# A change to a kernel

A Trainium2 kernel in raw Bass. Each change is traced through the code before it is run; then its result is given, and at the end why.

## The inputs

From the reference program:

~~~python
D_MODEL = 2048
BATCH = 1
SEQ = 256
DEPTH = 1
GLA_HEADS = 4
GLA_DK = (D_MODEL // 2) // GLA_HEADS
GLA_DV = D_MODEL // GLA_HEADS
GLA_GATE_RANK = 16
GLA_GATE_NORMALIZER = 16.0
GLA_CHUNK = 64
MLA_HEADS = 16
MLA_Q_RANK = D_MODEL // 4
MLA_KV_RANK = 512
MLA_NOPE = 128
MLA_ROPE = 64
MLA_V = 128
ROPE_THETA = 10000.0
Q_BLOCK = 128
FFN_HIDDEN = ((8 * D_MODEL // 3 + 255) // 256) * 256
NORM_EPS = 1e-6
N_MOD = 6
IN_WIDTHS = (GLA_HEADS * GLA_DK, GLA_HEADS * GLA_DK, GLA_HEADS * GLA_DV, GLA_HEADS * GLA_DV,
             GLA_GATE_RANK, MLA_Q_RANK, MLA_KV_RANK, MLA_ROPE, D_MODEL, D_MODEL)
IN_TOTAL = sum(IN_WIDTHS)
DEPTH_2 = 2
MEM_LEN = 256
HEAD_DIM = 128
MIX_W = D_MODEL
MEM_HEADS = 4
MEM_W = MEM_HEADS * HEAD_DIM
POOL_W = MIX_W - MEM_W
POOL_WINDOWS = (2, 4, 8, 16)
POOL_GROUPS = len(POOL_WINDOWS)
POOL_GC = POOL_W // POOL_GROUPS
NSA_W = MIX_W - MEM_W
NSA_HEADS = NSA_W // HEAD_DIM
NSA_KV_HEADS = 4
NSA_GROUP = NSA_HEADS // NSA_KV_HEADS
CMP_LEN = 32
def setup_inputs(seed=0):
    out = dict(first_inputs(seed))
    for name, value in second_inputs(seed + 1).items():
        if name != "x":
            out[name + "_2"] = value
    return out
def setup_inputs(seed=0):
    import zlib
    import numpy as np
    out = dict(_drawn_inputs(seed))
    spreads = {}
    factors = {'norm_mix_g': 8.0,
     'gla_onorm_g': 8.0,
     'mla_q_norm_g': 8.0,
     'mla_kv_norm_g': 8.0,
     'norm_ffn_g': 8.0,
     'mem_norm_g_2': 8.0,
     'a_pool_scale_2': 2.737,
     'kv_norm_g_2': 8.0,
     'cmp_pe_2': 4.339}
    for name, (base, spread) in spreads.items():
        noise = np.random.default_rng([zlib.crc32(name.encode()), seed]).standard_normal(out[name].shape)
        drawn = base * np.exp(spread * noise) if base else spread * noise
        out[name] = __import__('jax').numpy.asarray(drawn.astype(out[name].dtype))
    for name, factor in factors.items():
        out[name] = (out[name] * factor).astype(out[name].dtype)
    return out
~~~

## The kernel

This version passes the check below. Parts that the changes do not touch are left out, as marked.

~~~python
import math
from contextlib import ExitStack
import numpy as np
import concourse.bass as bass
from concourse import mybir
F32 = mybir.dt.float32
F32R = mybir.dt.float32r
I32 = mybir.dt.int32
ALU = mybir.AluOpType
ACT = mybir.ActivationFunctionType
AX = mybir.AxisListType
P = 128
S = 256
TT = S // P
D = 2048
DC = D // P
NT = 512
BLK = NT // P
EPS = 1e-6
GLA_H, GLA_DK, GLA_DV, RANK = 4, 256, 512, 16
LEVELS = 7
MLA_H, NOPE, ROPE, QR, KVR = 16, 128, 64, 512, 512
HALF_H = MLA_H // 2
FFN = 5632
FFN_PARTS = (6, 5)
MEM_H, HD = 4, 128
POOL_W, POOL_G, POOL_GC = 1536, 4, 384
NSA_H, NSA_G = 12, 4
CMP_LEN, CMP_STRIDE, CMP_HID = 32, 16, 256
NCMP = (S - CMP_LEN) // CMP_STRIDE + 1
# ... lines 31 to 61 left out
def constants():
# ... lines 63 to 65 left out
        at, w = CONST[name]
# ... lines 67 to 94 left out
    g[:, 0, LEVELS] = (s > i) / 16.0
    g[:, 1, LEVELS] = (s <= i) / 16.0
# ... lines 97 to 125 stand in the diff
             Product("pool_w", 4, 1, kc=3, width=POOL_GC), Product("pool_out", 4, 4),
             Product("nsa_kc", 1, 4), Product("nsa_vc", 1, 4),
# ... lines 128 to 133 left out
             Product("nsa_q", 3, 4), Product("nsa_gl", 1, 1, kc=16, width=P),
             Product("nsa_zq", 3, 4), Product("nsa_qm", 1, 4), Product("nsa_zm", 1, 4),
# ... lines 136 to 142 stand in the diff
LANDED = []
KIND = []
BEFORE = {"split": [0], "plain": [0], "ada": [0]}
_in_slot = [0] * 4
_p = _s = _t = _a = 0
# ... lines 148 to 154 stand in the diff
        for _kind, _is in (("split", _g.split and not _ada), ("plain", not _ada), ("ada", _ada)):
            BEFORE[_kind].append(BEFORE[_kind][-1] + _is)
    if _g.mode != "A":
# ... lines 158 to 164 stand in the diff
    _g.first_ahead = _i > 0 and PRODUCTS[_i - 1].ahead
    _g.precut = len(CUT_IN_NORM[_g.name][1]) if _g.name in CUT_IN_NORM else int(_g.first_ahead)
    G[_g.name] = _g
ADA_TILES = _a
class Norm:
    def __init__(self, name, n, split=True, sums="pairs"):
        self.name, self.n, self.split, self.sums = name, n, split, sums
NORMS = [Norm("mem0", DC), Norm("mem1", DC, sums="shared"), Norm("mix", DC), Norm("gla", DC, split=False, sums="heads"),
         Norm("cq", QR // P), Norm("ckv", KVR // P), Norm("ffn", DC, sums="tiles"),
         Norm("final1", DC, split=False, sums="tiles"), Norm("pool", DC), Norm("kv", DC, sums="tiles"),
         Norm("nsa", DC, sums="shared"), Norm("final2", DC, split=False, sums="tiles")]
N = {}
_a = _c = _k = _m = _pt = _pl = 0
for _g in NORMS:
    _g.k, _g.a0, _g.m0, _g.part0, _g.c0, _g.plain0 = _k, _a, _m, _pt, _c, _pl
# ... lines 180 to 182 left out
    _pt += 3 * (_g.sums == "tiles")
    _c += _g.n * _g.split
    _pl += _g.n * (not _g.split)
    N[_g.name] = _g
ROPES = [("mla_kr", 1), ("mla_q0", BLK), ("mla_q1", BLK), ("nsa_ks", BLK), ("nsa_kw", BLK), ("cmp_k", 1), ("nsa_q", NSA_H)]
ROPE0 = {}
_a = 0
# ... lines 190 to 196 stand in the diff
    if _g.name in STEPS:
        STEP0[_g.name] = _a
# ... lines 199 to 201 left out
class Steps:
    def __init__(self, eng, sem):
        self.eng, self.sem, self.n = eng, sem, 0
    def wait(self, ins):
        self.n += 1
        ins.then_inc(self.sem, 1)
        self.eng.wait_ge(self.sem, self.n)
def program(nc, A, out):
    with ExitStack() as ctx:
        def sem(name):
            return ctx.enter_context(nc.semaphore(name))
        base = (nc.sbuf_base + 63) // 64 * 64
        arena = ctx.enter_context(nc.sbuf_tensor("arena", [P, (nc.sbuf_usable_end - base - 64) // 4], F32))
        KB = 1024
        RAW, WHI, WLO, XB, HB, OB, BIG, SMALL = (k * KB for k in (0, 32, 48, 64, 80, 112, 144, 192))
        def at(name, off, shape, dt=F32):
            return nc.alloc_sbuf_tensor_at(name, shape, dt, offset=base + off)
# ... lines 219 to 238 left out
        gla_v = at("gla_v", BIG + 16 * KB, [P, TT, D])
        log_a = at("log_a", BIG + 32 * KB, [P, TT, GLA_H * GLA_DK])
# ... lines 241 to 248 stand in the diff
        gk_t = at("gk_t", BIG + 46 * KB + 512, [P, S])
        gla_sq = at("gla_sq", OB + 12 * KB, [P, GLA_H, BLK * S])
# ... lines 251 to 253 left out
        gate_b = at("gate_b", BIG, [P, DC, S])
        cq = at("cq", OB, [P, BLK, S])
        ckv = at("ckv", OB + 4 * KB, [P, BLK, S])
# ... lines 257 to 271 left out
        o_tmp = at("o_tmp", OB, [P, 2, BLK * S])
# ... lines 273 to 286 left out
        kc = at("kc", BIG, [P, NSA_G, S])
# ... lines 288 to 311 left out
        mod = keep("mod", [P, 6 * DC])
# ... lines 313 to 322 left out
        ada_acc = [probs_t[:, i, :] for i in range(2)]
# ... lines 324 to 327 left out
        misc_ps = [ctx.enter_context(nc.psum_tensor(f"misc_ps{i}", [P, 1024], F32)) for i in range(2)]
        bank = [misc_ps[i // 2][:, (i % 2) * 512:(i % 2 + 1) * 512] for i in range(4)]
# ... lines 330 to 332 left out
        def vec(name, i=0, n=1):
            a, _ = VECTORS[name]
            return cols[:, a + i:a + i + n]
        ident, ones = cst("ident"), cst("ones")
# ... lines 337 to 339 left out
        SCRATCH, SOURCE, DEST, GAIN = {}, {}, {}, {}
        SHIFT = {"mix": mod[:, 0:DC], "ffn": mod[:, 3 * DC:4 * DC]}
        RSTD = {"mix": rstd_mix}
        SQUARES = {"ffn": (sq_o, part_o), "final1": (sq_o, part_o), "kv": (sq_h, part_h), "final2": (sq_h, part_h)}
# ... lines 344 to 360 left out
        landed = [sem(f"landed{i}") for i in range(4)]
        cut_hi = sem("cut_hi")
        cut_lo = sem("cut_lo")
        piece_done = sem("piece_done")
        taken = [sem(f"taken{i}") for i in range(2)]
        silu_ready = sem("silu_ready")
        ada_step = sem("ada_step")
        ada_done = sem("ada_done")
        ada_sum = sem("ada_sum")
        tile_step = sem("tile_step")
        act_step, dve_step = sem("act_step"), sem("dve_step")
        ld_const, ld_vec, ld_x, ld_mem = sem("ld_const"), sem("ld_vec"), sem("ld_x"), sem("ld_mem")
        ld_pos, ld_gla, ld_gk = sem("ld_pos"), sem("ld_gla"), sem("ld_gk")
        ld_mkv, st_mkv, st_out = sem("ld_mkv"), sem("st_mkv"), sem("st_out")
        vec_turned, vec_ready, c_ready = sem("vec_turned"), sem("vec_ready"), sem("c_ready")
        turned = sem("turned")
        turn_out = [sem(f"turn_out{i}") for i in range(2)]
        nm_sq, nm_acc, nm_var, nm_std = sem("nm_sq"), sem("nm_acc"), sem("nm_var"), sem("nm_std")
        nm_part = sem("nm_part")
# ... lines 380 to 385 stand in the diff
        at_s, at_masked, at_max, at_exp = sem("at_s"), sem("at_masked"), sem("at_max"), sem("at_exp")
        at_p, at_t, at_pt, at_o, at_fin = (sem(f"at_{n}") for n in ("p", "t", "pt", "o", "fin"))
        pl_t, pl_hi, pl_lo = sem("pl_t"), sem("pl_hi"), sem("pl_lo")
        zp_sum, zp_hi, zp_ready = sem("zp_sum"), sem("zp_hi"), sem("zp_ready")
        hid_turned, hid_ready = sem("hid_turned"), sem("hid_ready")
# ... lines 391 to 394 left out
        ada_w, w_out = rows(A["ada_w"][0]), rows(A["w_out"][0])
        gla_wo, mla_wo = rows(A["gla_wo"][0]), rows(A["mla_wo"][0])
        wuq = A["mla_wuq"][0].rearrange("(c p) (h e) -> p c h e", p=P, e=NOPE + ROPE)
        wukv = A["mla_wukv"][0].rearrange("(c p) (h e) -> p c h e", p=P, e=2 * P)
        ffn_in, ffn_down = rows(A["ffn_w_in"][0]), rows(A["ffn_w_down"][0])
# ... lines 400 to 462 left out
        def per(i, n):
            return 0 if isinstance(i, int) and i == 0 else i * n
        def all_taken(eng, g):
            for b in range(2):
                n = (g.t1 - b + 1) // 2
                if n:
                    eng.wait_ge(taken[b], n)
        def tile_is_done(eng, g, i, tb):
            eng.wait_ge(piece_done, g.p0 + (tb + 1) * g.kp + per(i, g.body * g.kp))
        def last_taken(eng, g, i, tb):
# ... lines 473 to 481 stand in the diff
            unit = dict(nk=nk, scale=HD ** -0.5, add=None, mul=None, gate=None, z=None, first=True, last=True,
                        q=slice(tt * P, tt * P + P), apart=apart,
# ... lines 484 to 486 left out
        def mla_units(hf):
            def unit(h, tt):
# ... lines 489 to 492 left out
                return pair_unit(h, tt, nk, scores, lambda h: [mla_v[:, j, h * P:(h + 1) * P] for j in range(tt + 1)],
                                 scale=(NOPE + ROPE) ** -0.5, add=cst("causal")[:, 2 * P - nk:2 * P],
# ... lines 495 to 534 left out
        def _(sp):
# ... lines 536 to 538 left out
            for name, (at0, w) in VECTORS.items():
# ... lines 540 to 543 left out
                done = 0
                while done < w:
                    r, t = (at0 + done) % P, (at0 + done) // P
                    n = min(P - r, w - done)
                    sp.dma_start(vec_rows[r:r + n, t, :], v[done:done + n]).then_inc(ld_vec, 16)
# ... lines 549 to 551 left out
            sp.dma_start(mem_rows[:], mem_in.rearrange("(t p) d -> p t d", p=P)).then_inc(ld_mem, 16)
# ... lines 553 to 559 stand in the diff
                    if later:
                        sp.wait_ge(s_, max(BEFORE[kind][r - 3] * now, BEFORE[kind][r1 - 3] - n) + per(i, n))
# ... lines 562 to 571 stand in the diff
                    for tb in range(g.body):
                        for q in range(g.kp):
                            free_slot(g, i, ring(g, tb, q))
                            if g.mode == "A":
                                load_ada(g, i, tb, q)
                                continue
                            slot = ring(g, tb, q) % 4
                            src = SRC[name](i, tb, g, q)
                            dst = w_raw[slot][:, 0:g.kc * g.width].rearrange("p (c n) -> p c n", c=g.kc)
                            parts = [(dst, src)]
                            if len(src.shape) == 4:
                                dst = dst.rearrange("p c (h e) -> p c h e", h=src.shape[2])
                                parts = [(dst[:, c], src[:, c]) for c in range(g.kc)]
                            elif name == "mla_kr":
                                parts = [(dst[:, :, k * ROPE:(k + 1) * ROPE], src) for k in range(2)]
# ... lines 587 to 605 stand in the diff
                for name in ("mla_qn", "mla_qr", "mla_k", "mla_v"):
# ... lines 607 to 641 left out
        def _(pe):
            def mm(o, l, r, start, stop):
                return nc.tensor.matmul(o, l, r, start=start, stop=stop, skip_group_check=True)
            def product(name, x_hi, x_lo=None, ready=(), chunk_ready=None, between=()):
# ... lines 646 to 648 left out
                for i, _ in turns(pe, g):
                    for tb in range(g.body):
# ... lines 651 to 654 left out
                        for q in range(g.kp):
# ... lines 656 to 666 left out
                            for c in range(g.kc):
# ... lines 668 to 672 left out
                                for a, (wi, xx) in enumerate(passes):
# ... lines 674 to 688 left out
                                    else:
                                        for gg in range(NSA_G):
                                            last = mm(ps[0:NCMP, gg * HD:(gg + 1) * HD],
                                                      xk[:, gg * NCMP:(gg + 1) * NCMP], w[wi][:, c, :],
# ... lines 693 to 706 stand in the diff
            def norm(name):
                n = N[name]
                if n.sums == "pairs":
                    for j in range(n.n // 2):
                        pe.wait_ge(nm_sq, n.a0 + j + 1)
                        if j == 0 and n.k:
                            pe.wait_ge(nm_var, n.k)
                        for e in range(2):
                            last = mm(bank[0][:, 0:S], ones, SCRATCH[name][0][:, j % 2, e * S:(e + 1) * S],
                                      j == 0 and e == 0, j == n.n // 2 - 1 and e == 1)
                        last.then_inc(nm_acc, 1)
                elif n.sums == "tiles":
                    sq, part = SQUARES[name]
                    pe.wait_ge(nm_var, n.k)
                    for t in range(3):
                        pe.wait_ge(nm_part, n.part0 + t + 1)
                        mm(bank[0][:, 0:S], ones, part[:, t, :], t == 0, False)
                    pe.wait_ge(nm_sq, n.a0 + 4)
                    for c in range(3 * BLK, DC):
                        last = mm(bank[0][:, 0:S], ones, sq[:, c, :], False, c == DC - 1)
                    last.then_inc(nm_acc, 1)
# ... lines 728 to 808 left out
            done = lambda n: [(nm_lo, N[n].c0 + N[n].n)]
# ... lines 810 to 814 left out
            product("mem_v1", *h_mem)
# ... lines 816 to 836 stand in the diff
                for c in range(2):
                    last = mm(misc_ps[e % 2][:, c * 512:(c + 1) * 512],
# ... lines 839 to 882 left out
            for b in range(2):
                pe.wait_ge(taken[b], (G["gla_g"].t1 - b + 1) // 2)
# ... lines 885 to 892 stand in the diff
            rotate("mla_kr", cst("rot_mla"), [k_rope[:, :]])
# ... lines 894 to 973 left out
        def _(act):
            own = Steps(act, act_step)
            f = nc.scalar.activation
            def cut(g, i, s_, p, r):
                act.wait_ge(landed[r % 4], LANDED[r] + per(i, 16 * g.body * g.slots // 4))
                if s_ >= 2:
# ... lines 980 to 986 stand in the diff
                        if norm_ == name and c == chunk and not (e == 0 and G[product_].first_ahead):
                            cut_first(G[product_], e)
            def product(name, take=None, flat=False, between=()):
                g, between = G[name], iter(between)
                if g.split and not g.precut:
                    cut_first(g, 0)
                for i, last in turns(act, g, peel_last=g.split and not g.ahead, peel_first=g.precut > 1, flat=flat):
                    for tb in range(g.body):
                        if g.split:
                            for q in range(1, g.kp + 1):
# ... lines 997 to 1003 stand in the diff
                            tile_is_done(act, g, i, tb)
                            take(i, tb, g, ps, tk)
            def copy_to(dst, func=ACT.Copy, scale=1.0, pre=()):
                def take(i, tb, g, ps, tk):
                    for s_, v_ in pre:
                        if tb == 0:
                            act.wait_ge(s_, v_)
                    d = dst(i, tb, g)
                    n = int(np.prod(d.shape[1:]))
                    src = ps[0:d.shape[0], 0:n]
                    if len(d.shape) == 3:
                        src = src.rearrange("p (a b) -> p a b", a=d.shape[1])
                    elif len(d.shape) == 4:
                        src = src.rearrange("p (a b c) -> p a b c", a=d.shape[1], b=d.shape[2])
                    f(d, src, func, scale=scale).then_inc(tk, 1)
                return take
            def chunks(t):
                return lambda i, tb, g: t[:, bass.ds(per(i, g.body * BLK) + tb * BLK, BLK), :]
            def columns(t):
                return lambda i, tb, g: t[:, :, bass.ds(per(i, g.body * NT) + tb * NT, NT)]
            def norm(name):
                sums(name)
                apply(name)
# ... lines 1027 to 1102 left out
            for li in range(2):
# ... lines 1104 to 1109 left out
                    sums("mix")
                product(f"mem_v{li}", copy_to(lambda i, tb, g, li=li: mem_v_out[:, li]))
# ... lines 1112 to 1127 stand in the diff
                    if e >= 2:
                        act.wait_ge(gl_qk, e - 1)
                    if e < 2:
                        act.wait_ge(ld_gk, 32)
# ... lines 1132 to 1145 left out
            def silu_g(i, tb, g, ps, tk):
                if tb == 0:
                    act.wait_ge(gl_red, 2 * GLA_H)
                f(gla_tmp[:, tb % 2, :], ps[:], ACT.Silu).then_inc(silu_ready, 1)
            product("gla_g", silu_g, flat=True)
            product("gate_a", copy_to(chunks(merged), ACT.Sigmoid))
# ... lines 1152 to 1160 stand in the diff
                free = [(piece_done, G["gate_b"].p1)] if hf == 0 else [(at_o, U0["mla0"] + len(UNITS["mla0"]))]
# ... lines 1162 to 1225 left out
        def _(dve):
            v = nc.vector
            own = Steps(dve, dve_step)
            def f32(t):
                return t.bitcast(F32)
            def cut(g, i, s_, p, r):
                dve.wait_ge(cut_hi, s_ + 1 + per(i, g.body * g.kp))
# ... lines 1233 to 1243 stand in the diff
            def product(name, take=None, flat=False, between=()):
                g, between = G[name], iter(between)
                if g.split and not g.precut:
                    cut_first(g, 0)
                for i, last in turns(dve, g, peel_last=g.split and not g.ahead, peel_first=g.precut > 1, flat=flat):
# ... lines 1249 to 1280 stand in the diff
                    else:
                        ins.then_inc(ada_done, 1)
            def take_mod(a0, a1):
                dve.wait_ge(ada_sum, a1)
                m = slice(BLK * a0, BLK * a1)
                own.wait(v.tensor_tensor(mod[:, m], bank[3][:, m], vec("ada_b", 0, 6 * DC)[:, m], ALU.add))
            def gain(name, k, part):
                own.wait(v.scalar_tensor_tensor(gain_eff[:, k, :], mod[:, part * DC:(part + 1) * DC], 1.0,
                                                vec(name, 0, DC), ALU.add, ALU.mult))
            def step(i, tb, g, j, ins):
                ins.then_inc(tile_step, 1)
                k = STEPS[g.name]
                dve.wait_ge(tile_step, STEP0[g.name] + k * tb + j + 1 + per(i, k * g.body))
            def in_chunks(t, n=BLK):
                return t.rearrange("p (a b) -> p a b", a=n)
# ... lines 1296 to 1300 left out
            def norm(name):
                sums(name)
                apply(name)
# ... lines 1304 to 1390 left out
                            ins = v.tensor_scalar(p, sc, u["scale"], None, ALU.mult)
                        else:
                            ins = v.scalar_tensor_tensor(p, sc, u["scale"], both(u["add"]), ALU.mult, ALU.add)
# ... lines 1394 to 1406 left out
                            own.wait(v.tensor_tensor(rg, r, u["gate"], ALU.mult))
# ... lines 1408 to 1458 left out
            for tb in range(G["ada1"].tiles):
                for q in range(4):
                    ada_piece(G["ada1"], 0, tb, q)
# ... lines 1462 to 1476 stand in the diff
                    dve.wait_ge(gl_att, e - 1)
                dve.wait_ge(gl_ex, e + 1)
# ... lines 1479 to 1518 left out
            def gla_merge(i, tb, g, ps, tk):
                tile_is_done(dve, g, i, tb)
                m = some(merged, i, tb, g)
                v.tensor_tensor(m, m, in_chunks(ps[:]), ALU.mult).then_inc(tk, 1)
            all_taken(dve, G["gate_a"])
# ... lines 1524 to 1534 stand in the diff
            for hf in range(2):
                product(f"mla_qn{hf}")
# ... lines 1537 to 1541 left out
            def both_merge(i, tb, g, ps, tk):
# ... lines 1543 to 1545 left out
                step(i, tb, g, 0, v.tensor_tensor(t, in_chunks(ps[:]), some(gate_b, i, tb, g), ALU.mult))
                step(i, tb, g, 1, v.tensor_tensor(t, t, some(merged, i, tb, g), ALU.add))
# ... lines 1548 to 1554 stand in the diff
                    if t:
                        dve.wait_ge(nm_sq, N[squared].a0 + t)
                        sq, sums_ = SQUARES[squared]
                        v.tensor_reduce(sums_[:, t - 1, :], sq[:, (t - 1) * BLK:t * BLK, :].rearrange("p c n -> p n c"),
                                        AX.X, ALU.add).then_inc(nm_part, 1)
                def add(i, tb, g, ps, tk):
                    tile_is_done(dve, g, i, tb)
                    xx = some(x, i, tb, g)
# ... lines 1563 to 1576 stand in the diff
                if g.name == "ffn_in1":
                    dve.wait_ge(piece_done, G["ffn_down0"].p1)
                tile_is_done(dve, g, i, tb)
                dve.wait_ge(taken[g.t0 % 2], (g.t0 + tb - 1) // 2 + 1 + per(i, g.body // 2))
# ... lines 1581 to 1583 left out
                s0 = STEP0[g.name] + k * (tb // 2)
# ... lines 1585 to 1588 left out
                v.tensor_copy(hi, in_chunks(t)).then_inc(tile_step, 1)
                dve.wait_ge(tile_step, s0 + 2 + per(i, k * n))
# ... lines 1591 to 1597 stand in the diff
            all_taken(dve, G["pool_u"])
            bufs = (run_a, run_b)
            def double(j):
                src, d, sh, c0 = (bufs[(j - 1) % 2] if j else u_t), bufs[j % 2], 2 ** j, 3 * j
# ... lines 1602 to 1622 left out
            def pool_take(i, tb, g, ps, tk):
# ... lines 1624 to 1627 left out
                scale = cols[:, a:a + 3].unsqueeze(2).broadcast_to([P, 3, S])
# ... lines 1629 to 1632 left out
            dve.wait_ge(pl_lo, 1)
# ... lines 1634 to 1640 stand in the diff
                    if n_:
# ... lines 1642 to 1644 left out
                for gg in range(NSA_G):
                    pe_ = vec("cmp_pe_2", n_ * CMP_LEN + 16 * a, 16).unsqueeze(2).broadcast_to([P, 16, NCMP])
                    ins = v.tensor_tensor(z_pe[:, 16 * a:16 * a + 16, gg * NCMP:(gg + 1) * NCMP], z[:, :, gg, :],
# ... lines 1648 to 1678 left out
            v.tensor_copy(gates[:], bank[3][:, 0:TT * 3 * NSA_H].rearrange("p (a b) -> p a b", a=TT)).then_inc(gates_ready, 1)
            product("nsa_qm")
            product("nsa_zm")
# ... lines 1682 to 1688 stand in the diff
IN_NAMES = ("x", "c", "positions", "ada_w", "ada_b", "norm_mix_g", "w_in", "gla_gk_w", "gla_gk_b", "gla_onorm_g",
# ... lines 1690 to 1693 left out
def kernel(**inputs):
# ... lines 1695 to 1697 left out
    const, gla_const = constants()
# ... lines 1699 to 1701 left out
    A = {name[3:]: nc.dram_tensor(name, a.shape, mybir.dt.from_np(a.dtype), kind="ExternalInput").ap()
         for name, a in arrays.items()}
# ... lines 1704 to 1707 left out
~~~

## The check

Each version is built for the chip and then run in the instruction-level simulator with its race detector on. The run must end, and the outputs must be finite and agree with the reference within bounds. A version can fail by a data race, a semaphore race, a deadlock, NaN or inf, wrong values, a read of memory that it has not written, or a refusal by the build. The simulator fills memory that was never written with NaN and refuses most reads of bytes that still belong to an earlier tile.

## Change 1, to the kernel above

~~~diff
--- before.py
+++ after.py
@@ -97,29 +97,30 @@
     g[:, 2, LEVELS] = s == i
     return c, g.reshape(P, GLA_CONST_W)
 class Product:
-    def __init__(self, name, tiles, kp, kc=4, width=NT, split=True, mode="T", dmas=1, rider=False):
+    def __init__(self, name, tiles, kp, kc=4, width=NT, split=True, mode="T", dmas=1, rider=0):
         self.name, self.tiles, self.kp, self.kc, self.width = name, tiles, kp, kc, width
         self.split, self.mode, self.dmas, self.rider = split, mode, dmas, rider
-        self.slots = kp * (2 if rider and mode != "A" else 1)
+        self.slots = kp + (kp // rider if rider and mode != "A" else 0)
         for b in (2, 4):
             if (b * kp) % 4 == 0 and tiles % b == 0:
                 break
         self.body, self.turns = (b, tiles // b) if tiles % b == 0 and (b * kp) % 4 == 0 and mode != "A" else (tiles, 1)
-PRODUCTS = [Product("ada0", 3, 4, split=False, mode="A", rider=True),
-            Product("mem_k0", 1, 4, rider=True), Product("mem_v0", 1, 4, mode="N", rider=True),
-            Product("mem_k1", 1, 4, rider=True), Product("mem_v1", 1, 4, mode="N", rider=True),
-            Product("ada1", 1, 4, split=False, mode="A", rider=True),
-            Product("gla_q", 2, 4), Product("gla_k", 2, 4), Product("gla_v", 4, 4, mode="N"),
-            Product("gla_gk", 1, 1, kc=16, width=P),
-            Product("gla_g", 4, 4, rider=True), Product("gate_a", 4, 4, rider=True),
-            Product("gla_wo", 4, 4, rider=True),
+    def ada_tiles(self, n):
+        return n // self.rider if self.rider else 0
+PRODUCTS = [Product("ada0", 3, 4, split=False, mode="A", rider=1),
+            Product("mem_k0", 1, 4, rider=1), Product("mem_v0", 1, 4, mode="N", rider=1),
+            Product("mem_k1", 1, 4, rider=1), Product("mem_v1", 1, 4, mode="N", rider=1),
+            Product("ada1", 1, 4, split=False, mode="A", rider=1),
+            Product("gla_q", 2, 4, rider=2), Product("gla_gk", 1, 1, kc=16, width=P), Product("gla_k", 2, 4, rider=2), Product("gla_v", 4, 4, mode="N", rider=2),
+            Product("gla_g", 4, 4, rider=2), Product("gate_a", 4, 4, rider=2),
+            Product("gla_wo", 4, 4, rider=2),
             Product("mla_cq", 1, 4), Product("mla_ckv", 1, 4),
             Product("mla_kr", 1, 1, kc=16, width=P, dmas=2),
-            Product("gate_b", 4, 4, rider=True)]
+            Product("gate_b", 4, 4, rider=2)]
 for _h in range(2):
     PRODUCTS += [Product(f"mla_qn{_h}", 2, 1, dmas=4), Product(f"mla_qr{_h}", 1, 1, dmas=4),
                  Product(f"mla_k{_h}", 2, 1, dmas=4), Product(f"mla_v{_h}", 2, 1, mode="N", dmas=4)]
-PRODUCTS += [Product("mla_wo", 4, 4), Product("w_out", 4, 4)]
+PRODUCTS += [Product("mla_wo", 4, 4, rider=2), Product("w_out", 4, 4, rider=2)]
 for _h, _n in enumerate(FFN_PARTS):
     PRODUCTS += [Product(f"ffn_in{_h}", 2 * _n, 4), Product(f"ffn_down{_h}", 4, _n)]
 PRODUCTS += [Product("pool_u", 3, 4), Product("pool_zu", 3, 4), Product("pool_qm", 1, 4), Product("pool_zm", 1, 4),
@@ -136,7 +137,7 @@
              Product("nsa_out", 4, 4)]
 AT_START = {0: -1, 1: -1, 2: 9, 3: 13}
 CUT_IN_NORM = {"mem_k1": ("mem1", {0: -1, 1: -1, 2: 7, 3: 12}), "gla_q": ("mix", {0: 1, 1: 4, 2: 9, 3: 13}),
-               "gla_g": ("gla", {0: -1, 1: -1}), "gate_b": ("cq", {0: -1, 1: -1}),
+               "gla_g": ("gla", {0: -1, 1: -1}), "gate_b": ("ckv", {0: -1, 1: -1}),
                "ffn_in0": ("ffn", AT_START), "pool_u": ("pool", AT_START), "nsa_kc": ("kv", AT_START),
                "nsa_q": ("nsa", {0: 0, 1: 2, 2: 9, 3: 13})}
 G = {}
@@ -148,7 +149,7 @@
 for _i, _g in enumerate(PRODUCTS):
     _g.r0, _g.p0, _g.s0, _g.t0, _g.a0 = len(LANDED), _p, _s, _t, _a
     for _k in range(_g.tiles * _g.slots):
-        _ada = _g.mode == "A" or (_g.rider and _k % 2 == 1)
+        _ada = _g.mode == "A" or (_g.rider > 0 and _k % (_g.rider + 1) == _g.rider)
         _in_slot[len(LANDED) % 4] += 16 * (1 if _ada else _g.dmas)
         LANDED.append(_in_slot[len(LANDED) % 4])
         KIND.append("ada" if _ada else "split" if _g.split else "plain")
@@ -158,7 +159,7 @@
         _p += _g.tiles * _g.kp
         _s += _g.tiles * _g.kp * _g.split
         _t += _g.tiles
-    _a += _g.tiles * _g.rider
+    _a += _g.ada_tiles(_g.tiles)
     _g.p1, _g.t1 = _p, _t
     _next = PRODUCTS[_i + 1] if _i + 1 < len(PRODUCTS) else None
     _g.ahead = bool(_g.split and _next and _next.split and (_g.turns == 1 or _next.dmas == 1))
@@ -190,7 +191,7 @@
 for _n, _w in ROPES:
     ROPE0[_n] = _a
     _a += _w
-STEPS = {"gla_g": 2, "mla_wo": 3, "w_out": 1, "ffn_in0": 2, "ffn_down0": 1, "ffn_in1": 2, "ffn_down1": 1, "pool_w": 3}
+STEPS = {"gla_g": 2, "mla_wo": 3, "ffn_in0": 2, "ffn_in1": 2, "pool_w": 3}
 STEP0 = {}
 _a = 0
 for _g in PRODUCTS:
@@ -241,8 +242,7 @@
         gla_const = at("gla_const", OB, [P, 3, GLA_SLOTS, P])
         q_lev = at("q_lev", OB + 12 * KB, [P, 2, GLA_SLOTS, P])
         k_lev = at("k_lev", OB + 20 * KB, [P, 2, GLA_SLOTS, P])
-        gk_w = at("gk_w", OB + 12 * KB, [RANK, GLA_H * GLA_DK])
-        gk_b = at("gk_b", OB + 20 * KB, [1, GLA_H * GLA_DK])
+        gk_w = at("gk_w", OB + 12 * KB, [RANK + 1, GLA_H * GLA_DK])
         decay = [at("decay0", OB + 28 * KB, [P, GLA_SLOTS, P]), at("decay1", BIG + 40 * KB, [P, GLA_SLOTS, P])]
         gla_att = at("gla_att", BIG + 44 * KB, [P, 3, P])
         k_across = at("k_across", BIG + 44 * KB + 1536, [P, 2, P])
@@ -380,6 +380,7 @@
         nm_t, nm_hi, nm_lo, nm_plain = sem("nm_t"), sem("nm_hi"), sem("nm_lo"), sem("nm_plain")
         tab_arg, tab_ready = sem("tab_arg"), sem("tab_ready")
         rp_rot, rp_done = sem("rp_rot"), sem("rp_done")
+        gk_ones = sem("gk_ones")
         z_ready, z_abs, la_ready = sem("z_ready"), sem("z_abs"), sem("la_ready")
         gl_e, gl_ex, gl_qk, gl_att = sem("gl_e"), sem("gl_ex"), sem("gl_qk"), sem("gl_att")
         gl_red, gl_o, gl_out = sem("gl_red"), sem("gl_o"), sem("gl_out")
@@ -473,9 +474,14 @@
             t = g.t0 + tb - 1
             eng.wait_ge(taken[t % 2], t // 2 + 1 + per(i, g.body // 2))
         def ring(g, tb, q):
-            return g.r0 + tb * g.slots + q * (g.slots // g.kp)
-        def ring_ada(g, tb, q):
-            return ring(g, tb, q) + (g.mode != "A")
+            return g.r0 + tb * g.slots + q + (q // g.rider if g.rider and g.mode != "A" else 0)
+        def ada_buffer(g, a):
+            return a % 2 if g.rider == 1 else 0
+        def has_ada(g, q):
+            return g.rider and (q + 1) % g.rider == 0
+        def ada_place(g, tb, q):
+            return (g.a0 + tb // g.rider, tb % g.rider * g.kp // g.rider + q // g.rider,
+                    ring(g, tb, q) + (g.mode != "A"))
         def psum_tile(g, tb):
             return tile_ps[(g.t0 + tb) % 2], taken[(g.t0 + tb) % 2]
         def pair_unit(h, tt, nk, scores, v, apart=1, **rest):
@@ -553,7 +559,7 @@
             sp.dma_start(x_rows[:], x_in.rearrange("(t p) d -> p t d", p=P)).then_inc(ld_x, 16)
             def free_slot(g, i, r):
                 for kind, s_, n in (("split", cut_lo, g.body * g.kp * g.split),
-                                    ("plain", piece_done, g.body * g.kp), ("ada", ada_done, g.body * g.kp * g.rider)):
+                                    ("plain", piece_done, g.body * g.kp), ("ada", ada_done, 4 * g.ada_tiles(g.body))):
                     r1 = r + g.body * g.slots
                     now = r >= 4 and KIND[r - 4] == kind
                     later = g.turns > 1 and KIND[r1 - 4] == kind
@@ -562,10 +568,10 @@
                     elif now:
                         sp.wait_ge(s_, BEFORE[kind][r - 3])
             def load_ada(g, i, tb, q):
-                r = ring_ada(g, tb, q)
-                col = bass.ds(per(i, g.body * NT) + (g.a0 + tb) * NT, NT)
+                a, e, r = ada_place(g, tb, q)
+                col = bass.ds(per(i, g.ada_tiles(g.body) * NT) + a * NT, NT)
                 sp.dma_start(w_raw[r % 4][:].rearrange("p (c n) -> p c n", c=4),
-                             ada_w[:, 4 * q:4 * q + 4, col]).then_inc(landed[r % 4], 16)
+                             ada_w[:, 4 * e:4 * e + 4, col]).then_inc(landed[r % 4], 16)
             def load(name):
                 g = G[name]
                 for i, _ in turns(sp, g):
@@ -587,19 +593,19 @@
                             assert len(parts) == g.dmas
                             for d_, s_ in parts:
                                 sp.dma_start(d_, s_).then_inc(landed[slot], 16)
-                            if g.rider:
+                            if has_ada(g, q):
                                 free_slot(g, i, ring(g, tb, q) + 1)
                                 load_ada(g, i, tb, q)
             for name in ("ada0", "mem_k0", "mem_v0", "mem_k1", "mem_v1", "ada1"):
                 load(name)
+            sp.wait_ge(piece_done, G["mem_v1"].p1)
+            sp.dma_start(gk_w[0:RANK, :], A["gla_gk_w"][0]).then_inc(ld_gk, 16)
+            sp.dma_start(gk_w[RANK:RANK + 1, :], A["gla_gk_b"]).then_inc(ld_gk, 16)
             load("gla_q")
+            load("gla_gk")
             load("gla_k")
+            sp.dma_start(gla_const[:].rearrange("p a b c -> p (a b c)"), A["gla_const"]).then_inc(ld_gla, 16)
             load("gla_v")
-            load("gla_gk")
-            sp.wait_ge(nm_lo, N["mix"].c0 + DC)
-            sp.dma_start(gla_const[:].rearrange("p a b c -> p (a b c)"), A["gla_const"]).then_inc(ld_gla, 16)
-            sp.dma_start(gk_w[:], A["gla_gk_w"][0]).then_inc(ld_gk, 16)
-            sp.dma_start(gk_b[:], A["gla_gk_b"]).then_inc(ld_gk, 16)
             for name in ("gla_g", "gate_a", "gla_wo", "mla_cq", "mla_ckv", "mla_kr", "gate_b"):
                 load(name)
             for hf in range(2):
@@ -693,14 +699,14 @@
                                                       first and gg == 0, final)
                             last.then_inc(piece_done, 1)
                             do_next(between)
-                        if g.rider:
+                        if g.rider and (tb + 1) % g.rider == 0:
                             ada_total(g, i, tb)
             def ada_total(g, i, tb):
-                a = g.a0 + tb
-                pe.wait_ge(ada_done, 4 * (a + 1) + per(i, 4 * g.body))
+                a, n = g.a0 + tb // g.rider, g.ada_tiles(g.body)
+                pe.wait_ge(ada_done, 4 * (a + 1) + per(i, 4 * n))
                 for b in range(BLK):
-                    last = mm(bank[3][:, bass.ds(per(i, BLK * g.body) + BLK * a + b, 1)],
-                              ada_acc[a % 2][:, b * P:(b + 1) * P], ones[:, 0:1], True, True)
+                    last = mm(bank[3][:, bass.ds(per(i, BLK * n) + BLK * a + b, 1)],
+                              ada_acc[ada_buffer(g, a)][:, b * P:(b + 1) * P], ones[:, 0:1], True, True)
                 last.then_inc(ada_sum, 1)
             def of(t, c0=0):
                 return lambda tb, k: t[:, c0 + k, :]
@@ -816,21 +822,21 @@
             for tb in range(G["ada1"].tiles):
                 ada_total(G["ada1"], 0, tb)
             product("gla_q", *h, chunk_ready=as_normed("mix"))
-            product("gla_k", *h)
+            product("gla_gk", *h)
+            def gate_logits(j):
+                tt, half = j // 2, slice(j % 2 * 512, (j % 2 + 1) * 512)
+                if j == 0:
+                    all_taken(pe, G["gla_gk"])
+                    pe.wait_ge(ld_gk, 32)
+                if j >= 2:
+                    pe.wait_ge(la_ready, j - 1)
+                mm(bank[1 + j % 2], gk_t[0:RANK + 1, tt * P:(tt + 1) * P], gk_w[:, half], True, True).then_inc(z_ready, 1)
+            product("gla_k", *h, between=[lambda j=j: gate_logits(j) for j in range(4)])
             product("gla_v", *h)
-            product("gla_gk", *h)
-            all_taken(pe, G["gla_gk"])
-            pe.wait_ge(ld_gk, 32)
-            for tt in range(TT):
-                for e in range(2):
-                    half = slice(e * 512, (e + 1) * 512)
-                    mm(misc_ps[tt][:, half], gk_t[0:RANK, tt * P:(tt + 1) * P], gk_w[:, half], True, False)
-                    last = mm(misc_ps[tt][:, half], ones[0:1, :], gk_b[:, half], False, True)
-                last.then_inc(z_ready, 1)
             def decays(e):
                 hd, tt, d = e // 4, e // 2 % 2, e % 2
                 if e == 0:
-                    pe.wait_ge(la_ready, 2)
+                    pe.wait_ge(la_ready, 4)
                     pe.wait_ge(ld_gla, 16)
                 if e >= 2:
                     pe.wait_ge(gl_ex, e - 1)
@@ -885,8 +891,8 @@
             product("gla_wo", *o)
             product("mla_cq", *h)
             product("mla_ckv", *h)
+            norm("cq")
             product("mla_kr", *h)
-            norm("cq")
             norm("ckv")
             product("gate_b", *h)
             all_taken(pe, G["mla_kr"])
@@ -980,7 +986,7 @@
                     act.wait_ge(piece_done, p - 1 + per(i, g.body * g.kp))
                 f(w_hi[s_ % 2][:], w_raw[r % 4][:], ACT.Copy).then_inc(cut_hi, 1)
             def cut_first(g, e):
-                cut(g, 0, g.s0 + e, g.p0 + e, g.r0 + e * (g.slots // g.kp))
+                cut(g, 0, g.s0 + e, g.p0 + e, ring(g, e // g.kp, e % g.kp))
             def cut_in_norm(name, chunk):
                 for product_, (norm_, when) in CUT_IN_NORM.items():
                     for e, c in when.items():
@@ -997,7 +1003,7 @@
                                 e = tb * g.kp + q
                                 done = isinstance(i, int) and i == 0 and e < g.precut
                                 if not done and not (e == g.body * g.kp and last and not g.ahead):
-                                    cut(g, i, g.s0 + e, g.p0 + e, g.r0 + e * (g.slots // g.kp))
+                                    cut(g, i, g.s0 + e, g.p0 + e, ring(g, e // g.kp, e % g.kp))
                                 do_next(between)
                         if take:
                             ps, tk = psum_tile(g, tb)
@@ -1112,16 +1118,16 @@
             apply("mix")
             stored = [(st_mkv, 64)]
             pair = lambda c0: (lambda i, tb, g: qk[:, bass.ds(per(i, 2 * g.body) + 2 * tb, 2), c0:c0 + 2, :])
-            product("gla_q", copy_to(pair(0), scale=GLA_DK ** -0.5, pre=stored))
-            product("gla_k", copy_to(pair(2)))
-            product("gla_v", copy_to(columns(gla_v)))
-            product("gla_gk", copy_to(lambda i, tb, g: gk_t[0:RANK, :]))
-            for tt in range(TT):
-                act.wait_ge(z_ready, tt + 1)
-                la = log_a[:, tt, :]
-                own.wait(f(la, misc_ps[tt][:], ACT.Abs))
+            product("gla_q", copy_to(pair(0), scale=GLA_DK ** -0.5))
+            product("gla_gk", copy_to(lambda i, tb, g: gk_t[0:RANK, :], pre=[(gk_ones, 1)]))
+            def log_sigmoid(j):
+                act.wait_ge(z_ready, j + 1)
+                la = log_a[:, j // 2, j % 2 * 512:(j % 2 + 1) * 512]
+                own.wait(f(la, bank[1 + j % 2], ACT.Abs))
                 own.wait(f(la, la, ACT.Exp, scale=-1.0))
                 f(la, la, ACT.Ln, bias=1.0).then_inc(z_abs, 1)
+            product("gla_k", copy_to(pair(2)), between=[None] + [lambda j=j: log_sigmoid(j) for j in range(4)])
+            product("gla_v", copy_to(columns(gla_v), pre=stored))
             for k in range(2 * GLA_H):
                 for e in (2 * k, 2 * k + 1):
                     act.wait_ge(gl_e, e + 1)
@@ -1152,9 +1158,10 @@
             product("gla_wo")
             product("mla_cq", copy_to(lambda i, tb, g: cq[:, :, :], pre=[(piece_done, G["gla_wo"].p1)]))
             product("mla_ckv", copy_to(lambda i, tb, g: ckv[:, :, :]))
+            all_taken(act, G["mla_cq"])
+            norm("cq")
             product("mla_kr", copy_to(lambda i, tb, g: k_rope[:, :]))
             all_taken(act, G["mla_ckv"])
-            norm("cq")
             norm("ckv")
             product("gate_b", copy_to(chunks(gate_b), ACT.Sigmoid, pre=[(taken[b], (G["gla_g"].t1 - b + 1) // 2) for b in range(2)]), flat=True)
             for hf in range(2):
@@ -1233,11 +1240,11 @@
                 v.tensor_tensor(w_lo[s_ % 2][:], w_raw[r % 4][:], f32(w_hi[s_ % 2][:]),
                                 ALU.subtract).then_inc(cut_lo, 1)
             def cut_first(g, e):
-                cut(g, 0, g.s0 + e, g.p0 + e, g.r0 + e * (g.slots // g.kp))
+                cut(g, 0, g.s0 + e, g.p0 + e, ring(g, e // g.kp, e % g.kp))
             def cut_in_norm(name, chunk):
                 for product_, (norm_, when) in CUT_IN_NORM.items():
                     for e, c in when.items():
-                        if norm_ == name and c == chunk and e >= 2 and G[product_].rider:
+                        if norm_ == name and c == chunk and e >= 2 and G[product_].rider == 1:
                             ada_piece(G[product_], 0, 0, e - 2)
                         if norm_ == name and c == chunk and not (e == 0 and G[product_].first_ahead):
                             cut_first(G[product_], e)
@@ -1249,32 +1256,34 @@
                     for tb in range(g.body):
                         if g.split:
                             for q in range(1, g.kp + 1):
-                                if g.rider and not (isinstance(i, int) and i == 0 and tb * g.kp + q < g.precut - 1):
+                                done = g.rider == 1 and isinstance(i, int) and i == 0 and tb * g.kp + q < g.precut - 1
+                                if has_ada(g, q - 1) and not done:
                                     ada_piece(g, i, tb, q - 1)
                                 e = tb * g.kp + q
                                 done = isinstance(i, int) and i == 0 and e < g.precut
                                 if not done and not (e == g.body * g.kp and last and not g.ahead):
-                                    cut(g, i, g.s0 + e, g.p0 + e, g.r0 + e * (g.slots // g.kp))
+                                    cut(g, i, g.s0 + e, g.p0 + e, ring(g, e // g.kp, e % g.kp))
                                 do_next(between)
                         if take:
                             ps, tk = psum_tile(g, tb)
                             take(i, tb, g, ps, tk)
             def ada_piece(g, i, tb, q):
-                a, r = g.a0 + tb, ring_ada(g, tb, q)
+                a, e, r = ada_place(g, tb, q)
+                n = g.ada_tiles(g.body)
                 w = w_raw[r % 4][:].rearrange("p (c n) -> p c n", c=4)
-                acc = ada_acc[a % 2]
+                acc = ada_acc[ada_buffer(g, a)]
                 dve.wait_ge(landed[r % 4], LANDED[r] + per(i, 16 * g.body * g.slots // 4))
-                if q == 0 and a >= 2:
-                    dve.wait_ge(ada_sum, a - 1 + per(i, g.body))
+                if e == 0 and a >= 2:
+                    dve.wait_ge(ada_sum, a - (g.rider == 1) + per(i, n))
                 for c in range(4):
-                    k = 4 * q + c
+                    k = 4 * e + c
                     if k == 0:
                         ins = v.tensor_scalar(acc, w[:, c, :], c_act[:, 0:1], None, ALU.mult)
                     else:
                         if c == 0:
-                            dve.wait_ge(ada_done, 4 * a + q + per(i, 4 * g.body))
+                            dve.wait_ge(ada_done, 4 * a + e + per(i, 4 * n))
                         else:
-                            dve.wait_ge(ada_step, 12 * a + 3 * q + c + per(i, 12 * g.body))
+                            dve.wait_ge(ada_step, 12 * a + 3 * e + c + per(i, 12 * n))
                         ins = v.scalar_tensor_tensor(acc, w[:, c, :], c_act[:, k:k + 1], acc, ALU.mult, ALU.add)
                     if c < 3:
                         ins.then_inc(ada_step, 1)
@@ -1462,15 +1471,18 @@
             take_mod(0, 2 * DC // BLK)
             gain("norm_mix_g", 0, 1)
             apply("mix")
+            dve.wait_ge(nm_lo, N["mix"].c0 + DC)
+            v.memset(gk_t[0:32, :], 1.0).then_inc(gk_ones, 1)
             product("gla_q")
-            product("gla_k")
+            product("gla_gk")
+            def log_a_out(j):
+                dve.wait_ge(z_abs, j + 1)
+                la = log_a[:, j // 2, j % 2 * 512:(j % 2 + 1) * 512]
+                v.scalar_tensor_tensor(la, bank[1 + j % 2], 0.0, la, ALU.min, ALU.subtract).then_inc(la_ready, 1)
+            product("gla_k", between=[None, None] + [lambda j=j: log_a_out(j) for j in range(4)])
             product("gla_v")
-            product("gla_gk")
-            for tt in range(TT):
-                dve.wait_ge(z_abs, tt + 1)
-                v.scalar_tensor_tensor(log_a[:, tt, :], misc_ps[tt][:], 0.0, log_a[:, tt, :],
-                                       ALU.min, ALU.subtract).then_inc(la_ready, 1)
-            all_taken(dve, G["gla_gk"])
+            take_mod(2 * DC // BLK, 3 * DC // BLK)
+            all_taken(dve, G["gla_v"])
             def with_decays(k, d):
                 hd, tt, e = k // 2, k % 2, 2 * k + d
                 if k:
@@ -1524,11 +1536,11 @@
             product("gla_wo", gla_merge)
             product("mla_cq")
             product("mla_ckv")
+            norm("cq")
             product("mla_kr")
-            norm("cq")
             norm("ckv")
             product("gate_b", flat=True)
-            take_mod(2 * DC // BLK, ADA_TILES)
+            take_mod(3 * DC // BLK, 5 * DC // BLK)
             gain("norm_ffn_g", 1, 4)
             all_taken(dve, G["mla_kr"])
             rotate("mla_kr", [k_rope[:, :]])
@@ -1548,7 +1560,7 @@
                 split_to(i, tb, g, 2, t, some(h_hi, i, tb, g), some(h_lo, i, tb, g), tk)
             all_taken(dve, G["gate_b"])
             product("mla_wo", both_merge)
-            def residual(tmp, part=None, squared=None):
+            def residual(part=None, squared=None):
                 def take(i, tb, g, ps, tk):
                     add(i, tb, g, ps, tk)
                     t = i * g.body + tb if squared else 0
@@ -1563,14 +1575,15 @@
                     if part is None:
                         v.tensor_tensor(xx, xx, in_chunks(ps[:]), ALU.add).then_inc(tk, 1)
                         return
-                    gate = mod[:, bass.ds(per(i, g.body * BLK) + part * DC + tb * BLK, BLK)].unsqueeze(2)
-                    last_taken(dve, g, i, tb)
-                    t = in_chunks(tmp)
-                    step(i, tb, g, 0, v.tensor_tensor(t, in_chunks(ps[:]), gate.broadcast_to([P, BLK, S]), ALU.mult))
-                    v.tensor_tensor(xx, xx, t, ALU.add).then_inc(tk, 1)
+                    for c in range(BLK):
+                        cc = (i * g.body + tb) * BLK + c
+                        ins = v.scalar_tensor_tensor(x[:, cc, :], ps[:, c * S:(c + 1) * S], mod[:, part * DC + cc:part * DC + cc + 1],
+                                                     x[:, cc, :], ALU.mult, ALU.add)
+                    ins.then_inc(tk, 1)
                 return take
-            product("w_out", residual(o_tmp[:, 0, :], 2, "ffn"), flat=True)
+            product("w_out", residual(2, "ffn"), flat=True)
             norm("ffn")
+            take_mod(5 * DC // BLK, ADA_TILES)
             def up(i, tb, g, ps, tk):
                 if tb % 2 == 0:
                     return
@@ -1591,7 +1604,7 @@
                 v.tensor_tensor(lo, in_chunks(t), f32(hi), ALU.subtract).then_inc(tk, 1)
             for part in range(2):
                 product(f"ffn_in{part}", up)
-                product(f"ffn_down{part}", residual(o_tmp[:, 1, :], 5, "final1" if part else None), flat=part == 1)
+                product(f"ffn_down{part}", residual(5, "final1" if part else None), flat=True)
             norm("final1")
             norm("pool")
             product("pool_u")
@@ -1634,7 +1647,7 @@
             product("pool_w", pool_take)
             attention("mem_a")
             tables(1)
-            product("pool_out", residual(None, squared="kv"), flat=True)
+            product("pool_out", residual(squared="kv"), flat=True)
             norm("kv")
             def z_sum(n_, a):
                 if a == 0:
@@ -1682,7 +1695,7 @@
             all_taken(dve, G["nsa_zm"])
             attention("nsa")
             attention("mem_b")
-            product("nsa_out", residual(None, squared="final2"), flat=True)
+            product("nsa_out", residual(squared="final2"), flat=True)
             norm("final2")
             dve.wait_ge(turned, 12)
             v.tensor_copy(out_rows[:, 1, D // 2:], tile_ps[1][:]).then_inc(turn_out[1], 1)
~~~

### Trace

1. Hunks in order.
 - `Product`: rider becomes a ratio; gla_q/k/v, mla_wo and w_out gain riders; gla_gk moves before gla_k.
 - `CUT_IN_NORM`: gate_b is cut in ckv.
 - `_ada`, `_a`: new period and tile count. `STEPS`: w_out and ffn_down leave `tile_step`.
 - `gk_w` has 17 rows, `gk_b` is gone, `gk_ones` is new.
 - `ring`, `ada_place`, `ada_buffer`, `free_slot`, `load_ada`: new indices.
 - SP: gk_w is loaded earlier; gla_const follows gla_k; the `nm_lo` wait goes.
 - PE/ACT/DVE: logits in banks 1 and 2 run inside gla_k; norm("cq") precedes mla_kr.
 - ACT: `stored` moves from gla_q to gla_v.
 - DVE: `take_mod` runs in four parts; `residual` is fused and ffn_down is flat.

2. Ring arithmetic. For rider=2, kp=4: slots = 4 + 2 = 6. `ring` gives 0,1,3,4 and the ada pieces take 2,5, matching `_k % 3 == 2`. For rider=1: slots 8, pieces 0,2,4,6, ada at odd places. Mode A keeps 4. A body of 2 covers 12 places, so each slot gets 3 loads, 48 per turn, equal to `16 * g.body * g.slots // 4`. `ada_place` gives e = 0,1 for tb=0 and 2,3 for tb=1. The numbering closes.

3. Tile totals. ada0 3, mem 4, ada1 1 make 8 = 2·16/4. gla_q 1, gla_k 1, gla_v 2 reach 12; gla_g, gate_a, gla_wo, gate_b reach 20; mla_wo and w_out reach 24 = 6·16/4. The `take_mod` ranges 0–8, 8–12, 12–20, 20–24 match. `norm_ffn` uses columns 48–79, taken by tile 20; `residual(2)` uses 32–47; `residual(5)` uses 80–95, taken after the ffn norm. No column is consumed early.

4. Does one accumulator suffice for rider 2? A new one starts at `if e == 0 and a >= 2: dve.wait_ge(ada_sum, a ...)`, so for a=8 all eight totals have been read by PE, and for a=9 the gla_q total is complete. PE issues that total after tile 1, needing cuts and ada pieces already issued. In a looped product the wait rises by n=1 per turn. Closed, and no cycle appears.

5. Can the gla_k interleaving deadlock? PE after piece 0 issues logit 0 to bank 1, after piece 1 logit 1 to bank 2; after piece 2, logit 2 needs `la_ready` 1. ACT runs log_sigmoid(0) after cut 2, which needs only piece 0. DVE runs log_a_out(0) after cut 3, which needs piece 1 done and ACT's cut 3, placed after log_sigmoid(0). Logit 2 then proceeds. Logit 3 needs `la_ready` 2, given after DVE cut 4, needing piece 2. ACT's log_sigmoid(3) is after cut 5 and DVE's log_a_out(3) after cut 6. Each dependency points backwards, so it ends.

6. gk_t row 16: DVE `v.memset(gk_t[0:32, :], 1.0)` signals `gk_ones`; ACT waits for it before writing rows 0–15; PE waits for the ACT take and `ld_gk` 32. All 17 rows are written, starting at partition 0. Closed. The buffer that `stored` protects and the earlier users of OB+12 KB are in left-out lines, so neither decides.

7. gla_const after removal of `nm_lo`: SP has by then passed slot waits in gla_k needing cuts which DVE makes after its mix norm. The ordering survives through `cut_lo`.

8. cq moved before mla_kr: mla_kr's only piece is cut ahead in mla_ckv. gate_b piece 0 is cut in mla_kr and piece 1 in ckv, with `piece_done` already attainable. All three queues have the same order. In `residual`, four writes go to disjoint chunks of x, each with one PSUM tensor and a [P,1] scalar; the ScalarE/VectorE queues are strict FIFO, and the last one signals `tk`. The flat loop supplies integer i.

9. Bank 3 under the new rider sums. `ada_total` for tiles 8–11 writes `bank[3]` columns 32–47 during gla_q, gla_k and gla_v. `bank[3]` is `misc_ps[1][:, 512:1024]`. The reader is DVE's new `take_mod(2 * DC // BLK, 3 * DC // BLK)`, placed after product gla_v and waiting `ada_sum` 12. What does PE do after that twelfth total? It proceeds to `decays`.

10. Decays e=0: `pe.wait_ge(la_ready, 4)`, reached back in gla_k, and `ld_gla` 16; it writes misc_ps[0], banks 0 and 1. Decays e=1 takes no wait from `if e >= 2`, and `for c in range(2)` writes misc_ps[1]: c=0 bank 2, c=1 bank 3. Its inputs, log_a and gla_const, are ready. The removed scheme had DVE's read of misc_ps[1] signal `la_ready` 2, which protected bank 3 also. The new `la_ready` 4 comes from gla_k, before `take_mod`; `take_mod` itself signals only `dve_step` through `own.wait`.

11. Could another wait order decays(1) after the read? ACT's exp increments `gl_ex` and does not depend on this DVE instruction. DVE's first product after it would be signalled by `gl_qk`; PE might wait for that before decays(1) if it treated each e entirely before the next. The PE loop is left out. But the wait `gl_ex, e-1` only for e >= 2 is that of a two-buffer pipeline, where decays(1) goes out ahead of the first scores; ACT likewise takes e=0 and e=1 with no `gl_qk` wait. On that reading nothing orders the write with the read. The Trainium skill's PSUM page says a TensorE write and a VectorE read in one bank and quadrant must be semaphore-guarded, and collide even at disjoint columns.

12. Later sums: tiles 12–19 are read at the place where the older code read its remaining tiles. Tiles 20–23 are written after mla attention and read before the printed later users of the misc banks. Their accumulators share `probs_t`, but DVE writes them after its attention code. No second bank race is shown.

13. Ranking: the unguarded overwrite of bank 3 by decays(1) against `take_mod(8, 12)` is the one fault found. Its remaining uncertainty is the unseen PE loop order. If that loop waits on `gl_qk` first, the version would pass. The forecast is a data race, a bank conflict, in the GLA prologue.

Verdict before the run: it fails with a data race (chance of passing: 33 in 100).

### Result

The version failed with a data race.

~~~text
PsumBankConflict: PSUM bank conflict (core 0): DVE READ(misc_ps1) and the earlier PE WRITE(misc_ps1) both use PSUM bank 7, partitions 0-31, and nothing orders them: the earlier instruction is PE instruction #1931 and engine DVE is only synchronized with PE instructions through #1927.
Prior Instruction I-3804 :  PE Matmult out=[dt.float32@misc_ps1_set+512:[[1024, 128], [1, 512]]] in=[dt.float32@gla_const_76_set+512:[[3072, 128], [1, 512]], dt.float32@log_a_75_set+128:[[2048, 128], [1, 128]]] start_tensor_calc=True stop_tensor_calc=True tile_size=(128, 128) tile_position=(0, 0)  update:S[gl_e]++1
Current Instruction I-19836 : DVE TensorTensor wait:S[ada_sum]>=12 out=[dt.float32@mod_145_set+32:[[96, 128], [1, 16]]] in=[dt.float32@misc_ps1_set+544:[[1024, 128], [1, 16]], dt.float32@cols_144_set+48:[[344, 128], [1, 16]]] op=AluOpType.add  update:S[dve_step]++1
~~~

## Trying a fix

Steps 9 to 11 found this. The read waiting `ada_sum` 12 and writing `mod` from column 32 is `take_mod(8, 12)`. PE #1931, four matmuls past #1927, is the bank-3 half of decays(1), with nothing between. PE must wait for the read before decays; delaying the read would lose the sums.

~~~diff
--- before.py
+++ after.py
@@ -382,4 +382,5 @@
         rp_rot, rp_done = sem("rp_rot"), sem("rp_done")
         gk_ones = sem("gk_ones")
+        mod_taken = sem("mod_taken")
         z_ready, z_abs, la_ready = sem("z_ready"), sem("z_abs"), sem("la_ready")
         gl_e, gl_ex, gl_qk, gl_att = sem("gl_e"), sem("gl_ex"), sem("gl_qk"), sem("gl_att")
@@ -838,4 +839,5 @@
                 if e == 0:
                     pe.wait_ge(la_ready, 4)
+                    pe.wait_ge(mod_taken, 2)
                     pe.wait_ge(ld_gla, 16)
                 if e >= 2:
@@ -1290,8 +1292,9 @@
                     else:
                         ins.then_inc(ada_done, 1)
+            mod_steps = Steps(dve, mod_taken)
             def take_mod(a0, a1):
                 dve.wait_ge(ada_sum, a1)
                 m = slice(BLK * a0, BLK * a1)
-                own.wait(v.tensor_tensor(mod[:, m], bank[3][:, m], vec("ada_b", 0, 6 * DC)[:, m], ALU.add))
+                mod_steps.wait(v.tensor_tensor(mod[:, m], bank[3][:, m], vec("ada_b", 0, 6 * DC)[:, m], ALU.add))
             def gain(name, k, part):
                 own.wait(v.scalar_tensor_tensor(gain_eff[:, k, :], mod[:, part * DC:(part + 1) * DC], 1.0,
~~~

The second `take_mod` raises `mod_taken` to 2 on completion, and PE waits for 2 before its first decay matmul, so both misc tiles are free of that read. DVE needs only PE's twelfth total, issued in gla_v, so no cycle forms; the third increment follows total 20, after PE's wait. One more semaphore is used. The main risk is a second fault behind this one, in the later partial reads or the fused residual. Chance of passing: 77 in 100.

The patched version passed the check.

The run confirms that the `mod_taken` wait removes the conflict and that no second fault shows in the simulator; the patched version was not run on a chip. The patch cures the fault. Its wait stands at e = 0, though e = 1 would do, since the read touches only `misc_ps[1]`: decays(0) gives up its overlap with the read. The change is kept whole; its other hunks were not tested alone.

## Why change 1 failed

The rule is in the message and on the Trainium skill's PSUM page: a TensorE write and a VectorE read in one bank and quadrant need a semaphore between them. Before the change, gla_q, gla_k and gla_v had no riders, so no sums waited in bank 3, and `la_ready` 2 came from DVE's last read of `misc_ps[1]`. A chip can be harmed: an overlap raises `PSUM_COLLISION`, and a matmul landing first replaces the modulation sums. Which occurs is not run.

The trace in hindsight. Steps 9 and 10 decided it and hold. Step 11 guessed the left-out PE loop from the two-buffer waits; the message settles that guess, since the matmul updating `gl_e` is issued with nothing ordering it against the read. Steps 6, 7 and 8 lean partly on left-out lines (earlier users of the `gk_w` bytes, the norm bodies, `turns`). The patched version's passing run shows no fault there, in the simulator only. Step 12 has one false clause: tiles 20 to 23 are read after `norm("ffn")`, whose printed sums use `bank[0]`, so not before every printed later user of the misc banks. That is not bank 3, so its conclusion stands. The trace named no second fault. Recounted: 8, 12, 20 and 24 tiles, and 48 increments per slot and turn, hold.

To carry over. When a change adds a read of a PSUM bank, or makes the signal that guarded the bank come earlier, find the next write to that bank and quadrant by another engine. Check that this write waits for a semaphore raised by the read or by something ordered after the read, the first trips that skip a pipeline wait included.
